# A change to a kernel

A Trainium2 kernel in raw Bass. Each change is traced through the code before it is run; then its result is given, and at the end why.

## The inputs

From the reference program:

~~~python
D_MODEL = 1024
BATCH = 1
SEQ = 256
DEPTH = 1
HEAD_DIM = 64
DIL_GROUPS = ((128, 1), (512, 4), (2048, 16))
N_DIL_GROUPS = 3
DIL_HEADS = 4
MOBA_HEADS = 8
MOBA_BLOCK = 256
MOBA_TOPK = 3
MOBA_Q_CHUNK = 16
N_SELF_HEADS = N_DIL_GROUPS * DIL_HEADS + MOBA_HEADS
REL_BUCKETS = 32
REL_MAX_DIST = 2048
N_MEM = 256
CROSS_HEADS = 4
CROSS_HEAD_DIM = 128
PEER_HEADS = 8
PEER_N_KEYS = 128
PEER_N_EXPERTS = PEER_N_KEYS * PEER_N_KEYS
PEER_KEY_DIM = 256
PEER_TOPK = 16
PEER_TOKEN_CHUNK = 128
RMS_EPS = 1e-6
NEG_INF = -1e30
DIL_WIDTH = N_DIL_GROUPS * 3 * DIL_HEADS * HEAD_DIM
MOBA_WIDTH = 3 * MOBA_HEADS * HEAD_DIM
GATE_WIDTH = 2 * D_MODEL
IN_COLS = DIL_WIDTH + MOBA_WIDTH + GATE_WIDTH
kernel_name = 'hybrid_dilated_moba_peer_layer'
_drawn_inputs = setup_inputs
def setup_inputs(seed: int = 0) -> dict:
    key = jax.random.key(seed)
    ks = jax.random.split(key, 20)
    f32 = jnp.float32
    D = D_MODEL
    def nrm(k, shape, scale):
        return jax.random.normal(k, shape, f32) * scale
    def gain(k, shape):
        return 1.0 + 0.05 * jax.random.normal(k, shape, f32)
    wa = DIL_HEADS * HEAD_DIM
    wb = MOBA_HEADS * HEAD_DIM
    wc = CROSS_HEADS * CROSS_HEAD_DIM
    return {
        'x': nrm(ks[0], (BATCH, SEQ, D), 1.0),
        'mem': nrm(ks[1], (BATCH, N_MEM, D), 1.0),
        'rel_bias': nrm(ks[2], (REL_BUCKETS, N_SELF_HEADS), 0.5),
        'g_mix': gain(ks[3], (DEPTH, D)),
        'w_in': nrm(ks[4], (DEPTH, D, IN_COLS), D ** -0.5),
        'b_gate': nrm(ks[5], (DEPTH, GATE_WIDTH), 0.02),
        'w_branch_a': nrm(ks[6], (DEPTH, wa, D), wa ** -0.5),
        'w_branch_b': nrm(ks[7], (DEPTH, wb, D), wb ** -0.5),
        'w_out': nrm(ks[8], (DEPTH, D, D), D ** -0.5),
        'g_cross': gain(ks[9], (DEPTH, D)),
        'g_mem': gain(ks[10], (DEPTH, D)),
        'w_q_cross': nrm(ks[11], (DEPTH, D, wc), D ** -0.5),
        'w_kv_cross': nrm(ks[12], (DEPTH, D, 2 * wc), D ** -0.5),
        'w_o_cross': nrm(ks[13], (DEPTH, wc, D), wc ** -0.5),
        'g_ffn': gain(ks[14], (DEPTH, D)),
        'w_q_peer': nrm(ks[15], (DEPTH, D, PEER_HEADS * PEER_KEY_DIM), D ** -0.5),
        'peer_sub_keys': nrm(ks[16], (DEPTH, 2, PEER_N_KEYS, PEER_KEY_DIM // 2), (PEER_KEY_DIM // 2) ** -0.5),
        'peer_u': nrm(ks[17], (DEPTH, PEER_N_EXPERTS, D), D ** -0.5),
        'peer_v': nrm(ks[18], (DEPTH, PEER_N_EXPERTS, D), 0.5),
        'g_final': gain(ks[19], (D,)),
    }
def setup_inputs(seed=0):
    import zlib
    import numpy as np
    out = dict(_drawn_inputs(seed))
    spreads = {}
    factors = {'b_gate': 5.849, 'g_cross': 2.932}
    for name, (base, spread) in spreads.items():
        noise = np.random.default_rng([zlib.crc32(name.encode()), seed]).standard_normal(out[name].shape)
        drawn = base * np.exp(spread * noise) if base else spread * noise
        out[name] = jnp.asarray(drawn.astype(out[name].dtype))
    for name, factor in factors.items():
        out[name] = (out[name] * factor).astype(out[name].dtype)
    return out
~~~

## The kernel

This version passes the check below. Parts that the changes do not touch are left out, as marked.

~~~python
from contextlib import ExitStack
import numpy as np
import concourse.bass as bass
from concourse import mybir
ALU = mybir.AluOpType
ACT = mybir.ActivationFunctionType
AX = mybir.AxisListType
F32 = mybir.dt.float32
F32R = mybir.dt.float32r
U32 = mybir.dt.uint32
P = 128
D = 1024
S = 256
TILES = S // P
CHUNKS = D // P
HEAD_DIM = 64
DIL_HEADS, DIL_GROUPS = 4, 3
MOBA_HEADS = 8
SELF_HEADS = DIL_HEADS * DIL_GROUPS + MOBA_HEADS
SOFTMAXES = DIL_HEADS + MOBA_HEADS
CROSS_HEADS, CROSS_DIM = 4, 128
PEER_HEADS, PEER_KEYS, TOPK = 8, 128, 16
EPS = 1e-6
MASKED = -1e30
LINE = 383
LINE_PAD = 384
LINE_COPIES = 16
BIAS_AFTER = [f"qkv{4 + a}" for a in range(P // LINE_COPIES)]
PAIR_ROWS = [(0, 1, 16), (1, 1, 8), (2, 1, 5), (3, 1, 4), (4, 1, 3), (5, 3, 2), (8, 8, 1)]
PAIRS = sum(n * w for _, n, w in PAIR_ROWS)
PANEL = 2048
PANELS = ([f"qkv{j}" for j in range(15)] + [f"gate{j}" for j in range(8)]
# ... lines 33 to 35 left out
RAW_RING = 2
SPLIT_RING = 3
RING = 8
GROUP = 2
DIAGS = 4
UNITS = TILES * PEER_HEADS
SLOTS = UNITS * TOPK
BUFFERS = 16
H_ROWS_OVER = 3
AHEAD = 2
SOFTMAX_AFTER = 6
QUERIES_FIRST = 3
SPLIT_AT_SLOT = 5
SPLIT_AFTER_GELU = 1
QUERY_AFTER_GROUP = 3
SCORES_AFTER_GROUP = 5
LAST_IN_TURN = PANELS.index("qpeer2")
QUERY_UNITS = PEER_HEADS - QUERIES_FIRST
ALL_FROM = QUERY_UNITS * TOPK
BANKS = 4
LOADED_EARLY = {"qpeer5": 6, "qpeer6": 7, "qpeer7": 8}
EARLY_BEHIND = {"kv0": "qpeer5", "kv1": "qpeer6", "qpeer2": "qpeer7"}
FIRST_BUFFERS = [0, 1, 2, 3, 4, 5, 9, 10, 11, 12, 13]
JOINS = {48: 6, 64: 7, ALL_FROM: 8, ALL_FROM + 1: 14, ALL_FROM + 2: 15}
def ring_order():
    waiting, user = list(FIRST_BUFFERS), {}
    buffers, before = [], []
    for n in range(ALL_FROM + TOPK):
        b = JOINS[n] if n in JOINS else waiting.pop(0)
        waiting.append(b)
        buffers.append(b)
        before.append(user.get(b))
        user[b] = n
    return buffers, before
BUFFER_OF_SLOT, SLOT_BEFORE = ring_order()
def split_place(n):
    return n % SPLIT_RING if n < LAST_IN_TURN else LAST_IN_TURN % SPLIT_RING
def panel_before(n):
    return n - SPLIT_RING if n <= LAST_IN_TURN else n - 1
def self_softmax_heads(r):
    if r < DIL_HEADS:
        return [g * DIL_HEADS + r for g in range(DIL_GROUPS)]
    return [DIL_HEADS * DIL_GROUPS + r - DIL_HEADS]
def self_slots(r):
    if r < DIL_HEADS:
        return [r * DIL_GROUPS + g for g in range(DIL_GROUPS)]
    return [DIL_HEADS * DIL_GROUPS + r - DIL_HEADS]
GATE_AFTER_SCORES = {3: 0, 7: 1}
GATE_AFTER_TURN = {1: 2, 3: 3, 5: 4, 7: 5, 9: 6, 11: 7}
def product_order():
    order = []
    def add(name, engine):
        order.append((name, engine))
# ... lines 89 to 138 left out
PRODUCTS = product_order()
PLACE = {name: n for n, (name, _) in enumerate(PRODUCTS)}
TAKER = {name: "dve" if e == "both" else e for name, e in PRODUCTS}
def taken_count(name):
    return sum(1 for other, _ in PRODUCTS[:PLACE[name] + 1] if TAKER[other] == TAKER[name])
def high_count(name):
    return sum(1 for _, e in PRODUCTS[:PLACE[name] + 1] if e == "both")
def last_product_of_panel(panel):
    return {"branch_a": "branchA3", "branch_b0": "branchB1", "branch_b1": "branchB3",
            "ocross0": "ocross0_1", "ocross1": "ocross1_1"}.get(panel, panel)
def build(nc, x_in, mem_in, rel_bias, panels, keys_in, experts, gain_cols, gain_rows, ident_in,
          onehot_in, mask_in, iota_in, out):
    with ExitStack() as ctx:
        def sb(name, shape, dt=F32):
            return ctx.enter_context(nc.sbuf_tensor(name, shape, dt))
        def sem(name):
            return ctx.enter_context(nc.semaphore(name))
        line_dram = nc.dram_tensor("line_scratch", [LINE_COPIES, SELF_HEADS, LINE_PAD], F32)
        x = sb("x", [P, TILES, D])
        raw = sb("raw", [P, RAW_RING, PANEL])
        with (nc.sbuf_tensor("w_hi", [P, SPLIT_RING, PANEL], F32R) as w_hi,
              nc.sbuf_tensor("w_lo", [P, SPLIT_RING, PANEL], F32R) as w_lo,
              nc.sbuf_tensor("o_hi", [P, CHUNKS, S], F32R) as o_hi,
              nc.sbuf_tensor("o_lo", [P, CHUNKS, S], F32R) as o_lo):
# ... lines 163 to 166 left out
        ident = sb("ident", [P, P])
# ... lines 168 to 171 left out
        qpT = sb("qpT", [P, 2, 2, S])
        work = sb("work", [P, TOPK * PAIRS])
        neg_max = sb("neg_max", [P, SOFTMAXES, TILES])
        row_max = sb("row_max", [P, SOFTMAXES, TILES])
        row_sum = sb("row_sum", [P, SOFTMAXES, TILES])
        row_inv = sb("row_inv", [P, SOFTMAXES, TILES])
        c_max = sb("c_max", [P, CROSS_HEADS, TILES])
        c_neg = sb("c_neg", [P, CROSS_HEADS, TILES])
        c_sum = sb("c_sum", [P, CROSS_HEADS, TILES])
        c_inv = sb("c_inv", [P, CROSS_HEADS, TILES])
        sumsq = sb("sumsq", [P, 5, TILES])
        meansq = sb("meansq", [P, 5, TILES])
        root = sb("root", [P, 5, TILES])
        rstd = sb("rstd", [P, 5, TILES])
        spare = sb("spare", [P, 1])
        key_cur = sb("key_cur", [P, 2, PEER_KEYS])
        key_rest = sb("key_rest", [P, 2, PEER_KEYS])
        ranked = sb("ranked", [P, 2, 2, TOPK])
        ranked_i = sb("ranked_i", [P, 2, TOPK], U32)
        pairs = sb("pairs", [P, 2, PAIRS])
        pairs_rest = sb("pairs_rest", [P, PAIRS])
        top = sb("top", [P, TOPK])
        top_at = sb("top_at", [P, TOPK], U32)
        top_atf = sb("top_atf", [P, TOPK])
        expert_f = sb("expert_f", [P, TOPK])
        expert = sb("expert", [P, AHEAD, TOPK], U32)
        neg_top = sb("neg_top", [P, 1])
        top_exp = sb("top_exp", [P, TOPK])
        top_sum = sb("top_sum", [P, 1])
        top_inv = sb("top_inv", [P, 1])
        gate = sb("gate", [P, AHEAD, TOPK])
        dots = sb("dots", [P, TOPK])
        acts = sb("acts", [P, TOPK])
        diag = sb("diag", [P, DIAGS, P])
        arena = sb("arena", [P, 22528])
        def part(at, *shape):
            n = int(np.prod(shape))
            flat = arena[:, at:at + n]
            if len(shape) == 1:
                return flat
            names = "abc"[:len(shape)]
            return flat.rearrange(f"p ({' '.join(names)}) -> p {' '.join(names)}",
                                  **{k: v for k, v in zip(names, shape)})
# ... lines 215 to 217 left out
        bias = part(7680, SELF_HEADS, S)
# ... lines 219 to 236 left out
        ring = part(0, RING, 2 * D)
        scores = arena[:, 16384:16384 + TILES * PEER_HEADS * 2 * PEER_KEYS]
        h_rows = part(20480, TILES, D)
        g_ffn_row = part(11264, D)
        g_final_row = raw[:, (len(PANELS) - 2) % RAW_RING, 0:D]
        LATE = [2 * SPLIT_RING, 2 * SPLIT_RING + 1] + [
            i * SPLIT_RING + j for j in range(SPLIT_RING) if j != split_place(LAST_IN_TURN) for i in range(2)] + [
            i * SPLIT_RING + split_place(LAST_IN_TURN) for i in range(2)]
        def at_buffer(b):
            return ring[:, b, :] if b < RING else late_ring[:, LATE[b - RING], :]
        def buffer_of(u, s):
            first = isinstance(u, int) and u < QUERY_UNITS
            return BUFFER_OF_SLOT[u * TOPK + s if first else ALL_FROM + s]
        def slot(u, s):
            return at_buffer(buffer_of(u, s))
        def landed_count(u, s):
            if isinstance(u, int) and u < QUERY_UNITS:
                n = u * TOPK + s
                return 16 * BUFFER_OF_SLOT[:n + 1].count(BUFFER_OF_SLOT[n])
            before = BUFFER_OF_SLOT[:ALL_FROM].count(BUFFER_OF_SLOT[ALL_FROM + s])
            return u * 16 + 16 * (before - QUERY_UNITS + 1)
        def raw_panel(n):
            name = PANELS[n]
            return at_buffer(LOADED_EARLY[name]) if name in LOADED_EARLY else raw[:, n % RAW_RING, :]
        ps = ctx.enter_context(nc.psum_tensor("ps", [P, BANKS, 512], F32))
        y = ctx.enter_context(nc.psum_tensor("y", [P, TILES, D], F32))
        first_in = sem("first_in")
        small_in = sem("small_in")
        x_loaded = [sem(f"x_loaded{t}") for t in range(TILES)]
        mem_loaded = sem("mem_loaded")
        panel_in = [sem(f"panel_in{i}") for i in range(RAW_RING)]
# ... lines 268 to 295 left out
        c_exp_ready = sem("c_exp_ready")
        c_inv_ready = sem("c_inv_ready")
        c_probs_ready = sem("c_probs_ready")
        h_rows_ready = sem("h_rows_ready")
        route_step = sem("route_step")
        top_ready = sem("top_ready")
        top_exp_ready = sem("top_exp_ready")
        gate_step = sem("gate_step")
        experts_ready = sem("experts_ready")
        slot_in = [sem(f"slot_in{i}") for i in range(BUFFERS)]
        slot_free = sem("slot_free")
        dots_ready = sem("dots_ready")
        acts_ready = sem("acts_ready")
        diag_ready = sem("diag_ready")
        final_ready = sem("final_ready")
        out_done = sem("out_done")
        def bank(name):
            return ps[:, PLACE[name] % BANKS, :]
        NORM = {"mix": 0, "mem": 1, "cross": 2, "ffn": 3, "final": 4}
        SMALL = 5
        def gate_pair(j):
            if j in GATE_AFTER_SCORES.values():
                return qpT[:, j, :, :]
            return gates[:, 2 * j:2 * j + 2, :]
        def merged(c):
            return gates[:, c:c + 2, :]
        def wait_apart(eng, semaphore, value):
            eng.wait_ge(semaphore, value)
            eng.nop(nofuse=True)
        block = ctx.enter_context(nc.Block())
        @block.sync
        def _(sp):
            def load_panel(n):
                if n >= RAW_RING:
                    sp.wait_ge(w_lo_ready, n - RAW_RING + 1)
                sp.dma_start(raw[:, n % RAW_RING, :], panels[n]).then_inc(panel_in[n % RAW_RING], 16)
            for t in range(TILES):
                sp.dma_start(x[:, t, :], x_in[0, t * P:(t + 1) * P, :]).then_inc(x_loaded[t], 16)
            sp.dma_start(ident[:], ident_in).then_inc(first_in, 16)
            sp.dma_start(gains[:], gain_cols).then_inc(first_in, 16)
            load_panel(0)
            load_panel(1)
            sp.dma_start(iota[:], iota_in).then_inc(small_in, 16)
            sp.dma_start(rel_sb[0:rel_bias.shape[0]], rel_bias).then_inc(small_in, 16)
            sp.dma_start(onehot[0:rel_bias.shape[0]], onehot_in).then_inc(small_in, 16)
            sp.dma_start(line_mask[0:SELF_HEADS], mask_in).then_inc(small_in, 16)
            sp.dma_start(keys_rows, keys_in.rearrange("p k c -> k p c")).then_inc(small_in, 16)
            sp.dma_start(mem_rows, mem_in.rearrange("b (t p) d -> p (b t) d", p=P)).then_inc(mem_loaded, 16)
            for n, name in enumerate(PANELS):
                if n < RAW_RING:
                    continue
                if name not in LOADED_EARLY:
                    load_panel(n)
                if name in EARLY_BEHIND:
                    early = EARLY_BEHIND[name]
                    last_use = "ocross1_1" if early == "qpeer7" else f"probs_t{SELF_HEADS - 1}"
                    sp.wait_ge(product_ready, PLACE[last_use] + 1)
                    sp.dma_start(raw_panel(PANELS.index(early)), panels[PANELS.index(early)]
                                 ).then_inc(early_in[early], 16)
                if name == "qkv2":
                    sp.wait_ge(taken["dve"], taken_count("line"))
                    sp.dma_start(line_dram.ap().rearrange("q h c -> h q c"),
                                 line[0:SELF_HEADS].unsqueeze(1).to_broadcast([SELF_HEADS, LINE_COPIES, LINE_PAD])
                                 ).then_inc(line_out, 16)
                if name in BIAS_AFTER:
                    a = BIAS_AFTER.index(name)
                    if a == 0:
                        sp.wait_ge(line_out, 16)
                    sp.dma_start(bias[a * LINE_COPIES:(a + 1) * LINE_COPIES, :, :],
                                 bass.AP(line_dram, P - 1 - a * LINE_COPIES,
                                         [[SELF_HEADS * LINE_PAD - 1, LINE_COPIES], [LINE_PAD, SELF_HEADS], [1, S]])
                                 ).then_inc(bias_in, 16)
                if name == "qcross0":
                    sp.wait_ge(merged_ready, CHUNKS // 2)
                    sp.dma_start(g_ffn_row, gain_rows[0:1].to_broadcast([P, D])).then_inc(rows_in, 16)
            sp.wait_ge(w_lo_ready, PANELS.index("qpeer4") + 1)
            sp.dma_start(g_final_row, gain_rows[1:2].to_broadcast([P, D])).then_inc(final_row_in, 16)
            for t in range(TILES):
                for half in range(2):
                    sp.wait_ge(final_ready, 2 * t + half + 1)
                    cols = slice(half * 512, (half + 1) * 512)
                    sp.dma_start(out[0, t * P:(t + 1) * P, cols], x[:, t, cols]).then_inc(out_done, 16)
            sp.wait_ge(out_done, 16 * 2 * TILES)
        @block.tensor
        def _(pe):
            def begin(name):
                n = PLACE[name]
                if n >= BANKS:
                    before = PRODUCTS[n - BANKS][0]
                    pe.wait_ge(taken[TAKER[before]], taken_count(before))
                return bank(name)
            def panel(name):
                n = PANELS.index(name)
                pe.wait_ge(w_lo_ready, n + 1)
                return w_hi[:, split_place(n), :], w_lo[:, split_place(n), :]
            def split_product(dst, stationary, moving, first, last):
                pe.matmul(dst, stationary[0], moving[0], start=first, stop=False)
                pe.matmul(dst, stationary[0], moving[1], start=False, stop=False)
                return pe.matmul(dst, stationary[1], moving[0], start=False, stop=last)
            def cut(pair, *index):
                return tuple(part[index] for part in pair)
            def turn(stage, xn):
                pe.wait_ge(xn_ready, NORM[stage] + 1)
                for c in range(4):
                    b = begin(f"turn_{stage}{c}")
                    for k in range(2):
                        for t in range(TILES):
                            mm = pe.transpose(b[:, k * S + t * P:k * S + (t + 1) * P],
                                              xn[:, t, (2 * c + k) * P:(2 * c + k + 1) * P], ident[:])
                    mm.then_inc(product_ready, 1)
            def channels_by_tokens(name, acts_t, stage=None):
                w = panel(name)
                b = begin(name)
                for blk in range(2):
                    for k in range(CHUNKS):
                        if stage and blk == 0 and k % 2 == 0:
                            all_taken(f"turn_{stage}{k // 2}")
                        at = k * S + blk * P
                        mm = split_product(b[:, blk * S:(blk + 1) * S], cut(w, slice(None), slice(at, at + P)),
                                           cut(acts_t, slice(None), k, slice(None)), k == 0, k == CHUNKS - 1)
                mm.then_inc(product_ready, 1)
            def tokens_by_channels(name, acts_t):
                w = panel(name)
                b = begin(name)
                for t in range(TILES):
                    for k in range(CHUNKS):
                        mm = split_product(b[:, t * S:(t + 1) * S],
                                           cut(acts_t, slice(None), k, slice(t * P, (t + 1) * P)),
                                           cut(w, slice(None), slice(k * S, (k + 1) * S)), k == 0, k == CHUNKS - 1)
                mm.then_inc(product_ready, 1)
            def all_taken(name):
                for e in ("act", "dve"):
                    count = sum(1 for other, _ in PRODUCTS[:PLACE[name] + 1] if TAKER[other] == e)
                    if count:
                        pe.wait_ge(taken[e], count)
            h_pair = (h_hi, h_lo)
            o = (o_hi, o_lo)
            pe.wait_ge(first_in, 32)
            turn("mix", mix_xn)
            pe.wait_ge(small_in, 16 * SMALL)
            nb = rel_bias.shape[0]
            b = begin("line")
            pe.matmul(b[0:SELF_HEADS, 0:LINE_PAD], rel_sb[0:nb], onehot[0:nb],
                      start=True, stop=True).then_inc(product_ready, 1)
            b = begin("keys")
            for p in range(2):
                mm = pe.transpose(b[:, p * P:(p + 1) * P], keys_rows[:, p, :], ident[:])
            mm.then_inc(product_ready, 1)
            for j in range(15):
                if j in VALUE_PANELS:
# ... lines 446 to 449 left out
            for r in range(SOFTMAXES):
                for s, head in zip(self_slots(r), self_softmax_heads(r)):
# ... lines 452 to 455 left out
                    pe.matmul(b[:, 0:P], q[:, 0:P], k[:, 0:P], start=True, stop=True)
                    pe.matmul(b[:, P:3 * P], q[:, P:S], k, start=True, stop=True).then_inc(product_ready, 1)
                if r in GATE_AFTER_SCORES:
                    channels_by_tokens(f"gate{GATE_AFTER_SCORES[r]}", h_pair)
            for r in range(SOFTMAXES + 1):
                if r < SOFTMAXES:
                    pe.wait_ge(probs_ready, r + 1)
                    for s in self_slots(r):
                        b = begin(f"probs_t{s}")
                        for i in range(3):
                            mm = pe.transpose(b[:, i * P:(i + 1) * P], probs[:, s, i * P:(i + 1) * P], ident[:])
                        mm.then_inc(product_ready, 1)
                if r in GATE_AFTER_TURN:
                    channels_by_tokens(f"gate{GATE_AFTER_TURN[r]}", h_pair)
                if r >= 1:
# ... lines 471 to 474 left out
                    for i, head in enumerate(heads):
# ... lines 476 to 478 left out
                        mm = pe.matmul(b[lo:lo + HEAD_DIM, P:S], v[:, 1, :], pt[:, S:3 * P],
                                       start=False, stop=(i == len(heads) - 1))
                    mm.then_inc(product_ready, 1)
            turn("mem", mem_rows)
            all_taken(f"self_o{SOFTMAXES - 1}")
            for branch, first_chunk, chunks in (("A", 0, 2), ("B", 2, 4)):
                for c in range(4):
# ... lines 486 to 488 left out
                    for i in range(2):
                        col = (2 * c + i) * P % width
                        for k in range(chunks):
                            at = k * width + col
                            mm = split_product(b[:, i * S:(i + 1) * S], cut(w, slice(None), slice(at, at + P)),
                                               cut(o, slice(None), first_chunk + k, slice(None)),
                                               k == 0, k == chunks - 1)
                    mm.then_inc(product_ready, 1)
            all_taken("turn_mem3")
            for j in range(2):
                channels_by_tokens(f"kv{j}", h_pair)
            pe.wait_ge(merged_ready, CHUNKS // 2)
            for j in range(4):
                tokens_by_channels(f"out{j}", o)
# ... lines 503 to 509 left out
            for n in range(CROSS_HEADS):
                b = begin(f"cross_score{n}")
                for t in range(TILES):
                    mm = pe.matmul(b[:, t * S:(t + 1) * S], qcT[:, n, t * P:(t + 1) * P], ckT[:, n, :],
                                   start=True, stop=True)
                mm.then_inc(product_ready, 1)
            for n in range(CROSS_HEADS + 1):
                if n < CROSS_HEADS:
                    b = begin(f"cross_probs_t{n}")
                    pe.wait_ge(c_probs_ready, n + 1)
                    for m in range(TILES):
                        for t in range(TILES):
                            mm = pe.transpose(b[:, m * S + t * P:m * S + (t + 1) * P],
                                              c_probs[:, n, t * S + m * P:t * S + (m + 1) * P], ident[:])
                    mm.then_inc(product_ready, 1)
                if n >= 1:
                    b = begin(f"cross_o{n - 1}")
                    all_taken(f"cross_probs_t{n - 1}")
                    for m in range(TILES):
                        mm = pe.matmul(b[:, 0:S], cV[:, m, (n - 1) * P:n * P],
                                       c_probsT[:, (n - 1) % 2, m * S:(m + 1) * S],
                                       start=(m == 0), stop=(m == TILES - 1))
                    mm.then_inc(product_ready, 1)
            all_taken(f"cross_o{CROSS_HEADS - 1}")
            for t in range(TILES):
                for j in range(2):
                    w = panel(f"ocross{j}")
                    b = begin(f"ocross{j}_{t}")
                    for k in range(CROSS_HEADS):
                        mm = split_product(b, cut(o, slice(None), k, slice(t * P, (t + 1) * P)),
                                           cut(w, slice(None), slice(k * 512, (k + 1) * 512)),
                                           k == 0, k == CROSS_HEADS - 1)
                    mm.then_inc(product_ready, 1)
            turn("ffn", ffn_xn)
            def use_group(u, t, g):
                pe.wait_ge(diag_ready, u * (TOPK // GROUP) + (g + 1))
                for s in range(g * GROUP, (g + 1) * GROUP):
                    row = slot(u, s)
                    for half in range(2):
                        at = D + half * 512
                        mm = pe.matmul(y[:, t, half * 512:(half + 1) * 512], diag[:, s % DIAGS, :],
                                       row[:, at:at + 512], start=False, stop=False,
                                       skip_group_check=True)
                    mm.then_inc(slot_free, 1)
            def start_output(t, half):
                pe.matmul(y[:, t, half * 512:(half + 1) * 512], ident[:],
                          x[:, t, half * 512:(half + 1) * 512], start=True, stop=False,
                          skip_group_check=True)
            def key_score(h):
                b = begin(f"key_score{h}")
                all_taken(f"qpeer{h}")
                for t in range(TILES):
                    for p in range(2):
                        mm = pe.matmul(b[:, (2 * t + p) * P:(2 * t + p + 1) * P],
                                       qpT[:, h % 2, p, t * P:(t + 1) * P], keysT[:, p, :],
                                       start=True, stop=True)
                mm.then_inc(product_ready, 1)
            for h in range(QUERIES_FIRST):
                channels_by_tokens(f"qpeer{h}", h_pair, "ffn" if h == 0 else None)
# ... lines 569 to 571 left out
                if h == 0:
                    start_output(0, 1)
                    start_output(1, 0)
                    start_output(1, 1)
            for u in range(QUERY_UNITS):
                later = QUERIES_FIRST + u
                for g in range(TOPK // GROUP):
                    use_group(u, 0, g)
                    if g == QUERY_AFTER_GROUP:
                        channels_by_tokens(f"qpeer{later}", h_pair)
                    if g == SCORES_AFTER_GROUP:
                        key_score(later)
            with pe.Fori(QUERY_UNITS, PEER_HEADS) as u:
                for g in range(TOPK // GROUP):
                    use_group(u, 0, g)
            with pe.Fori(PEER_HEADS, UNITS) as u:
                for g in range(TOPK // GROUP):
                    use_group(u, 1, g)
        @block.scalar
        def _(act):
            split = [0]
            def split_panel(n):
                if PANELS[n] in LOADED_EARLY:
                    act.wait_ge(early_in[PANELS[n]], 16)
                else:
                    act.wait_ge(panel_in[n % RAW_RING], 16 * (n // RAW_RING + 1))
                if n >= SPLIT_RING:
                    act.wait_ge(product_ready, PLACE[last_product_of_panel(PANELS[panel_before(n)])] + 1)
                nc.scalar.copy(w_hi[:, split_place(n), :], raw_panel(n)).then_inc(w_hi_ready, 1)
                split[0] += 1
            def pace(name):
                while split[0] <= min(PANELS.index(name) + 2, len(PANELS) - 1):
                    split_panel(split[0])
            def take(name):
                act.wait_ge(product_ready, PLACE[name] + 1)
                return bank(name)
            def took(instruction):
                instruction.then_inc(taken["act"], 1)
            def squares(stage, rows):
                n = NORM[stage]
                for t in range(TILES):
                    if stage == "mix":
                        act.wait_ge(x_loaded[t], 16)
                    nc.scalar.activation(y[:, t, :], rows[:, t, :], ACT.Square,
                                         accum_out=sumsq[:, n, t:t + 1]).then_inc(sumsq_ready, 1)
            def roots(stage):
                n = NORM[stage]
                act.wait_ge(meansq_ready, n + 1)
                nc.scalar.activation(root[:, n, :], meansq[:, n, :], ACT.Sqrt).then_inc(root_ready, 1)
            def load_sqrt_table():
                nc.scalar.activation(spare[:, 0:1], row_sum[:, 0, 0:1], ACT.Sqrt)
            def turned(stage, dst, gain):
                for c in range(4):
                    b = take(f"turn_{stage}{c}")
                    for k in range(2):
                        i = nc.scalar.activation(dst[:, 2 * c + k, :], b[:, k * S:(k + 1) * S], ACT.Copy,
                                                 scale=gains[:, gain + 2 * c + k:gain + 2 * c + k + 1])
                    i.then_inc(high_ready, 1)
# ... lines 630 to 645 left out
            def take_gate(j):
                pace(f"gate{j}")
                b = take(f"gate{j}")
                for k in range(2):
                    at = 2 * j + k
                    i = nc.scalar.activation(gate_pair(j)[:, k, :], b[:, k * S:(k + 1) * S], ACT.Tanh,
                                             bias=half_b[:, at:at + 1], scale=0.5)
                took(i)
# ... lines 654 to 715 left out
            for t in range(TILES):
                act.wait_ge(taken["dve"], taken_count(f"ocross1_{t}"))
                nc.scalar.activation(y[:, t, :], x[:, t, :], ACT.Square,
                                     accum_out=sumsq[:, NORM["ffn"], t:t + 1]).then_inc(sumsq_ready, 1)
                pace("ocross1")
            roots("ffn")
            turned("ffn", h_hi, 3 * CHUNKS)
            def expert_softmax(n):
                act.wait_ge(top_ready, n)
                nc.scalar.activation(top_exp[:], top[:], ACT.Exp, bias=neg_top[:, 0:1],
                                     accum_out=top_sum[:, 0:1]).then_inc(top_exp_ready, 1)
            def gelu(u, g):
                act.wait_ge(dots_ready, u * (TOPK // GROUP) + (g + 1))
                nc.scalar.activation(acts[:, g * GROUP:(g + 1) * GROUP], dots[:, g * GROUP:(g + 1) * GROUP],
                                     ACT.Gelu).then_inc(acts_ready, 1)
            by_unit = scores.rearrange("p (t h k) -> p t h k", t=TILES, h=PEER_HEADS)
            def take_query(h):
                b = take(f"qpeer{h}")
                took(nc.scalar.copy(qpT[:, h % 2, :, :].rearrange("p a b -> p (a b)"), b))
            def take_scores(h):
                b = take(f"key_score{h}")
                took(nc.scalar.copy(by_unit[:, :, h, :], b.rearrange("p (t k) -> p t k", t=TILES)))
# ... lines 738 to 743 left out
            for u in range(QUERY_UNITS):
# ... lines 745 to 753 left out
                take_scores(later)
            with act.Fori(QUERY_UNITS, UNITS - AHEAD) as u:
                for g in range(TOPK // GROUP):
                    gelu(u, g)
                    if g == SOFTMAX_AFTER:
                        expert_softmax(u + AHEAD + 1)
            for g in range(TOPK // GROUP):
                gelu(UNITS - 2, g)
            def final_squares(t):
                nc.scalar.activation(x[:, t, :], y[:, t, :], ACT.Square,
                                     accum_out=sumsq[:, NORM["final"], t:t + 1]).then_inc(sumsq_ready, 1)
                act.wait_ge(meansq_ready, NORM["final"] + t + 1)
                nc.scalar.activation(root[:, NORM["final"], t:t + 1], meansq[:, NORM["final"], t:t + 1],
                                     ACT.Sqrt).then_inc(root_ready, 1)
            act.wait_ge(slot_free, PEER_HEADS * TOPK)
            final_squares(0)
            for g in range(TOPK // GROUP):
                gelu(UNITS - 1, g)
            load_sqrt_table()
            act.wait_ge(slot_free, UNITS * TOPK)
            final_squares(1)
        @block.vector
        def _(dve):
            def take(name):
                dve.wait_ge(product_ready, PLACE[name] + 1)
                return bank(name)
            def took(instruction):
                instruction.then_inc(taken["dve"], 1)
            split = [0]
            def split_panel(n):
                dve.wait_ge(w_hi_ready, n + 1)
                nc.vector.tensor_tensor(w_lo[:, split_place(n), :], raw_panel(n),
                                        w_hi[:, split_place(n), :].bitcast(F32), ALU.subtract
                                        ).then_inc(w_lo_ready, 1)
                split[0] += 1
            def pace(name):
                while split[0] <= min(PANELS.index(name) + 2, len(PANELS) - 1):
                    split_panel(split[0])
            def inverse_roots(stage):
                n = NORM[stage]
                dve.wait_ge(sumsq_ready, TILES * (n + 1))
                nc.vector.tensor_scalar(meansq[:, n, :], sumsq[:, n, :], 1.0 / D, EPS, ALU.mult, ALU.add
                                        ).then_inc(meansq_ready, 1)
                dve.wait_ge(root_ready, n + 1)
                nc.vector.reciprocal(rstd[:, n, :], root[:, n, :]).then_inc(rstd_ready, 1)
                dve.wait_ge(rstd_ready, n + 1)
            def normalise(stage, rows, xn):
                inverse_roots(stage)
                for t in range(TILES):
                    i = nc.vector.tensor_scalar(xn[:, t, :], rows[:, t, :], rstd[:, NORM[stage], t:t + 1], None,
                                                ALU.mult)
                i.then_inc(xn_ready, 1)
            def turned(stage, hi, lo, gain):
                for c in range(4):
                    b = take(f"turn_{stage}{c}")
                    dve.wait_ge(high_ready, high_count(f"turn_{stage}{c}"))
                    for k in range(2):
                        n = 2 * c + k
                        i = nc.vector.scalar_tensor_tensor(lo[:, n, :], b[:, k * S:(k + 1) * S],
                                                           gains[:, gain + n:gain + n + 1],
                                                           hi[:, n, :].bitcast(F32), ALU.mult, ALU.subtract)
                    took(i)
            normalise("mix", x, mix_xn)
            dve.wait_ge(first_in, 32)
            nc.vector.tensor_scalar(half_b[:], gains[:, 32:48], 0.5, None, ALU.mult).then_inc(half_b_ready, 1)
            split_panel(0)
            turned("mix", h_hi, h_lo, CHUNKS)
# ... lines 821 to 828 left out
            def self_inverse(r):
                dve.wait_ge(exp_ready, r + 1)
                nc.vector.reciprocal(row_inv[:, r, :], row_sum[:, r, :]).then_inc(row_inv_ready, 1)
            dve.wait_ge(bias_in, 16 * (P // LINE_COPIES))
            for r in range(SOFTMAXES):
# ... lines 834 to 900 left out
            for h in range(CROSS_HEADS + 2):
                if h < CROSS_HEADS:
                    dve.wait_ge(taken["act"], taken_count(f"cross_score{h}"))
                    nc.vector.reciprocal(c_inv[:, h, :], c_sum[:, h, :]).then_inc(c_inv_ready, 1)
                    dve.wait_ge(c_inv_ready, h + 1)
                    for t in range(TILES):
# ... lines 907 to 929 left out
            STEPS = 14
            def after_step(u, k):
                wait_apart(dve, route_step, u * STEPS + k)
            def route_step_of(u, k, parity):
# ... lines 934 to 979 left out
                elif k == 9:
                    after_step(u, 9)
                    nc.vector.max(top[:, 8:16], pairs_rest[:])
                    nc.vector.tensor_scalar(neg_top[:], top[:, 0:1], -1.0, None, ALU.mult).then_inc(route_step, 1)
                elif k == 10:
                    after_step(u, 10)
# ... lines 986 to 1006 left out
            def route(u):
                for k in range(16):
                    route_step_of(u, k, u % AHEAD)
            def gate_weights(u, parity):
                dve.wait_ge(top_exp_ready, u + 1)
                nc.vector.reciprocal(top_inv[:], top_sum[:]).then_inc(gate_step, 1)
                dve.wait_ge(gate_step, u * 2 + 1)
                nc.vector.tensor_scalar(gate[:, parity, :], top_exp[:], top_inv[:, 0:1], None, ALU.mult
                                        ).then_inc(gate_step, 1)
            def weights_diag(u, g, parity):
                dve.wait_ge(acts_ready, u * (TOPK // GROUP) + (g + 1))
                if g == 0:
                    dve.wait_ge(gate_step, u * 2 + 2)
                if not isinstance(u, int) or u or g * GROUP >= DIAGS - GROUP:
                    dve.wait_ge(slot_free, u * TOPK + (GROUP * (g + 1) - DIAGS))
                for s in range(g * GROUP, (g + 1) * GROUP):
                    i = nc.vector.tensor_scalar(diag[:, s % DIAGS, :], ident[:], acts[:, s:s + 1],
                                                gate[:, parity, s:s + 1], ALU.mult, ALU.mult)
                i.then_inc(diag_ready, 1)
            def dot(u, t, s):
                dve.wait_ge(slot_in[buffer_of(u, s)], landed_count(u, s))
                row = slot(u, s)[:, 0:D]
                i = nc.vector.tensor_tensor_reduce(row, row, h_rows[:, t, :], 1.0, 0.0, ALU.mult,
                                                   ALU.add, dots[:, s:s + 1])
                if s % GROUP == GROUP - 1:
                    i.then_inc(dots_ready, 1)
            def use_unit(u, t, parity, late_query=None, routed=True):
                for s in range(TOPK):
                    dot(u, t, s)
                    if s % GROUP == 0 and s > 0:
                        weights_diag(u, s // GROUP - 1, parity)
                    if s == SPLIT_AT_SLOT and late_query is not None:
                        split_panel(PANELS.index(f"qpeer{late_query}"))
                    if routed:
                        route_step_of(u + AHEAD, s, parity)
                weights_diag(u, TOPK // GROUP - 1, parity)
                if routed:
                    gate_weights(u + AHEAD, parity)
            route(0)
            dve.wait_ge(rows_in, 16)
            dve.wait_ge(xn_ready, NORM["ffn"] + 1)
            for t in range(TILES):
                i = nc.vector.tensor_tensor(h_rows[:, t, :], ffn_xn[:, t, :], g_ffn_row, ALU.mult)
# ... lines 1050 to 1059 left out
            use_unit(UNITS - 2, 1, 0, routed=False)
            def finish(t):
                n = NORM["final"]
                dve.wait_ge(sumsq_ready, TILES * n + t + 1)
                nc.vector.tensor_scalar(meansq[:, n, t:t + 1], sumsq[:, n, t:t + 1], 1.0 / D, EPS, ALU.mult, ALU.add
                                        ).then_inc(meansq_ready, 1)
                dve.wait_ge(root_ready, n + t + 1)
                nc.vector.reciprocal(rstd[:, n, t:t + 1], root[:, n, t:t + 1]).then_inc(rstd_ready, 1)
                dve.wait_ge(rstd_ready, n + t + 1)
                for half in range(2):
                    cols = slice(half * 512, (half + 1) * 512)
                    nc.vector.scalar_tensor_tensor(x[:, t, cols], y[:, t, cols], rstd[:, n, t:t + 1],
                                                   g_final_row[:, cols], ALU.mult, ALU.mult
                                                   ).then_inc(final_ready, 1)
            dve.wait_ge(final_row_in, 16)
            finish(0)
            use_unit(UNITS - 1, 1, 1, routed=False)
            finish(1)
        @block.gpsimd
        def _(pool):
            for r in range(SOFTMAXES):
                pool.wait_ge(row_inv_ready, r + 1)
                s0, n = self_slots(r)[0], len(self_slots(r))
                for t in range(TILES):
                    pr = probs[:, s0:s0 + n, t * P:t * P + (t + 1) * P]
                    i = nc.gpsimd.tensor_scalar(pr, pr, row_inv[:, r, t:t + 1], None, ALU.mult)
                i.then_inc(probs_ready, 1)
            for j in range(8):
                pool.wait_ge(taken["act"], taken_count(f"gate{j}"))
                g = gate_pair(j)
                nc.gpsimd.tensor_scalar(g, g, 0.5, 0.5, ALU.mult, ALU.add).then_inc(gates_ready, 1)
            for c in range(4):
                pool.wait_ge(taken["dve"], taken_count(f"branchB{c}"))
                m = merged(2 * c)
                nc.gpsimd.tensor_tensor(m, m, gates[:, CHUNKS + 2 * c:CHUNKS + 2 * c + 2, :], ALU.add
                                        ).then_inc(merged_sum, 1)
            for c in range(4):
                pool.wait_ge(merged_hi, c + 1)
                nc.gpsimd.tensor_tensor(o_lo[:, 2 * c:2 * c + 2, :], merged(2 * c),
                                        o_hi[:, 2 * c:2 * c + 2, :].bitcast(F32), ALU.subtract
                                        ).then_inc(merged_ready, 1)
            def issue(u, s, parity):
                nc.gpsimd.indirect_dma_start(
                    out=slot(u, s), out_offset=None, in_=experts,
                    in_offset=bass.IndirectOffsetOnAxis(ap=expert[:, parity, s:s + 1], axis=0),
                ).then_inc(slot_in[buffer_of(u, s)], 16)
            for u in range(QUERY_UNITS):
                pool.wait_ge(experts_ready, u + 1)
                for s in range(TOPK):
                    n = u * TOPK + s
                    if n == H_ROWS_OVER:
                        pool.wait_ge(h_rows_ready, 1)
                    if n == FIRST_BUFFERS.index(10):
                        pool.wait_ge(product_ready, PLACE["qpeer1"] + 1)
                    if n in JOINS:
                        early = [name for name in LOADED_EARLY if LOADED_EARLY[name] == JOINS[n]][0]
                        pool.wait_ge(w_lo_ready, PANELS.index(early) + 1)
                    if SLOT_BEFORE[n] is not None:
                        wait_apart(pool, slot_free, SLOT_BEFORE[n] + 1)
                    issue(u, s, u % AHEAD)
            def gather_unit(u, parity, new_buffers=0):
                pool.wait_ge(experts_ready, u + 1)
                for s in range(TOPK):
                    if s >= new_buffers:
                        wait_apart(pool, slot_free, u * TOPK + (s + 1 - BUFFERS))
                    issue(u, s, parity)
            pool.wait_ge(product_ready, PLACE[f"qpeer{PEER_HEADS - 1}"] + 1)
            gather_unit(QUERY_UNITS, QUERY_UNITS % AHEAD, len([n for n in JOINS if n >= ALL_FROM]))
            with pool.Fori(QUERY_UNITS + 1, UNITS, AHEAD) as u:
                for k in range(AHEAD):
                    gather_unit(u + k, (QUERY_UNITS + 1 + k) % AHEAD)
VALUE_PANELS = {2, 5, 8, 13, 14}
def copy_kv(copy, j, b, ckT, cV):
    if j < 2:
        return copy(ckT[:, 2 * j:2 * j + 2, :].rearrange("p a b -> p (a b)"), b)
    return copy(cV[:, :, (j - 2) * S:(j - 1) * S], b.rearrange("p (t c) -> p t c", t=TILES))
def copy_qkv(copy, j, b, qT, kT, vv):
    if j < 9:
        kind, four = j % 3, j // 3
    else:
        kind, four = (j - 9) // 2, 3 + (j - 9) % 2
    if kind == 2:
        return copy(vv[:, :, four * S:(four + 1) * S], b.rearrange("p (t c) -> p t c", t=TILES))
    dst = (qT, kT)[kind]
    return copy(dst[:, 2 * four:2 * four + 2, :].rearrange("p a b -> p (a b)"), b)
def self_o_high(copy, r, b, o_hi):
    lo = HEAD_DIM * (r % 2)
    return copy(o_hi[lo:lo + HEAD_DIM, r // 2, :], b[lo:lo + HEAD_DIM, 0:S])
def self_o_low(tensor_tensor, r, b, o_hi, o_lo):
    lo = HEAD_DIM * (r % 2)
    return tensor_tensor(o_lo[lo:lo + HEAD_DIM, r // 2, :], b[lo:lo + HEAD_DIM, 0:S],
                         o_hi[lo:lo + HEAD_DIM, r // 2, :].bitcast(F32), ALU.subtract)
def distance_buckets():
    n = np.arange(S)
    nf = np.maximum(n, 1).astype(np.float32)
    large = 16 + (np.log(nf / np.float32(16)) / np.float32(np.log(128.0)) * np.float32(16)).astype(np.int32)
    return np.where(n < 16, n, np.minimum(large, 31))
# ... lines 1157 to 1160 left out
    for at in range(LINE):
# ... lines 1162 to 1171 left out
    return np.eye(P, dtype=np.float32), onehot, mask, iota
def column_panels(w, width=256):
    k, n = w.shape
    return w.reshape(k // P, P, n // width, width).transpose(2, 1, 0, 3).reshape(n // width, P, k // P * width)
def kernel(**inputs):
# ... lines 1177 to 1188 left out
    ident, onehot, mask, iota = shape_constants()
# ... lines 1190 to 1198 left out
    args = [nc.dram_tensor(k, v.shape, mybir.dt.from_np(v.dtype), kind="ExternalInput").ap()
            for k, v in arrays.items()]
    out = nc.dram_tensor("out", a["x"].shape, F32, kind="ExternalOutput").ap()
# ... lines 1202 to 1205 left out
~~~

## The check

Each version is built for the chip and then run in the instruction-level simulator with its race detector on. The run must end, and the outputs must be finite and agree with the reference within bounds. A version can fail by a data race, a semaphore race, a deadlock, NaN or inf, wrong values, a read of memory that it has not written, or a refusal by the build. The simulator fills memory that was never written with NaN and refuses most reads of bytes that still belong to an earlier tile.

## Change 1, to the kernel above

~~~diff
--- before.py
+++ after.py
@@ -184,6 +184,7 @@
         root = sb("root", [P, 5, TILES])
         rstd = sb("rstd", [P, 5, TILES])
         spare = sb("spare", [P, 1])
+        half_sq = sb("half_sq", [P, 3])
         key_cur = sb("key_cur", [P, 2, PEER_KEYS])
         key_rest = sb("key_rest", [P, 2, PEER_KEYS])
         ranked = sb("ranked", [P, 2, 2, TOPK])
@@ -249,6 +250,8 @@
             return BUFFER_OF_SLOT[u * TOPK + s if first else ALL_FROM + s]
         def slot(u, s):
             return at_buffer(buffer_of(u, s))
+        last_squares = slot(UNITS - 1, 0)[:, 0:D]
+        gained = slot(UNITS - 1, 1)[:, 0:D]
         def landed_count(u, s):
             if isinstance(u, int) and u < QUERY_UNITS:
                 n = u * TOPK + s
@@ -308,6 +311,16 @@
         acts_ready = sem("acts_ready")
         diag_ready = sem("diag_ready")
         final_ready = sem("final_ready")
+        last_dot = sem("last_dot")
+        last_act = sem("last_act")
+        last_diag = sem("last_diag")
+        first_half_summed = sem("first_half_summed")
+        half_sq_ready = sem("half_sq_ready")
+        first_sq_ready = sem("first_sq_ready")
+        last_root_ready = sem("last_root_ready")
+        last_rstd_ready = sem("last_rstd_ready")
+        scaled_by_gain = sem("scaled_by_gain")
+        last_scaled = sem("last_scaled")
         out_done = sem("out_done")
         def bank(name):
             return ps[:, PLACE[name] % BANKS, :]
@@ -370,11 +383,10 @@
                     sp.dma_start(g_ffn_row, gain_rows[0:1].to_broadcast([P, D])).then_inc(rows_in, 16)
             sp.wait_ge(w_lo_ready, PANELS.index("qpeer4") + 1)
             sp.dma_start(g_final_row, gain_rows[1:2].to_broadcast([P, D])).then_inc(final_row_in, 16)
-            for t in range(TILES):
-                for half in range(2):
-                    sp.wait_ge(final_ready, 2 * t + half + 1)
-                    cols = slice(half * 512, (half + 1) * 512)
-                    sp.dma_start(out[0, t * P:(t + 1) * P, cols], x[:, t, cols]).then_inc(out_done, 16)
+            for n, (t, half) in enumerate(((0, 0), (0, 1), (1, 0))):
+                sp.wait_ge(final_ready, n + 1)
+                cols = slice(half * 512, (half + 1) * 512)
+                sp.dma_start(out[0, t * P:(t + 1) * P, cols], x[:, t, cols]).then_inc(out_done, 16)
             sp.wait_ge(out_done, 16 * 2 * TILES)
         @block.tensor
         def _(pe):
@@ -584,9 +596,21 @@
             with pe.Fori(QUERY_UNITS, PEER_HEADS) as u:
                 for g in range(TOPK // GROUP):
                     use_group(u, 0, g)
-            with pe.Fori(PEER_HEADS, UNITS) as u:
+            with pe.Fori(PEER_HEADS, UNITS - 1) as u:
                 for g in range(TOPK // GROUP):
                     use_group(u, 1, g)
+            for g in range(TOPK // GROUP - 1):
+                use_group(UNITS - 1, 1, g)
+            for s in range(TOPK - GROUP, TOPK):
+                pe.wait_ge(last_diag, s - (TOPK - GROUP) + 1)
+                row = slot(UNITS - 1, s)
+                for half in range(2):
+                    at = D + half * 512
+                    mm = pe.matmul(y[:, 1, half * 512:(half + 1) * 512], diag[:, s % DIAGS, :],
+                                   row[:, at:at + 512], start=False, stop=False, skip_group_check=True)
+                    if s == TOPK - 1 and half == 0:
+                        mm.then_inc(first_half_summed, 1)
+                mm.then_inc(slot_free, 1)
         @block.scalar
         def _(act):
             split = [0]
@@ -767,11 +791,28 @@
                                      ACT.Sqrt).then_inc(root_ready, 1)
             act.wait_ge(slot_free, PEER_HEADS * TOPK)
             final_squares(0)
-            for g in range(TOPK // GROUP):
+            for g in range(TOPK // GROUP - 1):
                 gelu(UNITS - 1, g)
+            for s in range(TOPK - GROUP, TOPK):
+                act.wait_ge(last_dot, s - (TOPK - GROUP) + 1)
+                nc.scalar.activation(acts[:, s:s + 1], dots[:, s:s + 1], ACT.Gelu).then_inc(last_act, 1)
             load_sqrt_table()
+            act.wait_ge(first_half_summed, 1)
+            nc.scalar.activation(last_squares[:, 0:512], y[:, 1, 0:512], ACT.Square, scale=D ** -0.5,
+                                 accum_out=half_sq[:, 0:1]).then_inc(half_sq_ready, 1)
             act.wait_ge(slot_free, UNITS * TOPK)
-            final_squares(1)
+            nc.scalar.activation(last_squares[:, 512:D], y[:, 1, 512:D], ACT.Square, scale=D ** -0.5,
+                                 accum_out=half_sq[:, 1:2]).then_inc(half_sq_ready, 1)
+            act.wait_ge(half_sq_ready, 2)
+            act.wait_ge(first_sq_ready, 1)
+            nc.scalar.activation(root[:, NORM["final"], 1:2], half_sq[:, 1:2], ACT.Sqrt, bias=half_sq[:, 2:3]
+                                 ).then_inc(last_root_ready, 1)
+            act.wait_ge(last_rstd_ready, 1)
+            act.wait_ge(scaled_by_gain, 2)
+            nc.scalar.activation(x[:, 1, 512:D], gained[:, 512:D], ACT.Copy, scale=rstd[:, NORM["final"], 1:2]
+                                 ).then_inc(last_scaled, 1)
+            act.wait_ge(last_scaled, 1)
+            act.dma_start(out[0, P:S, 512:D], x[:, 1, 512:D]).then_inc(out_done, 16)
         @block.vector
         def _(dve):
             def take(name):
@@ -1028,8 +1069,15 @@
                 row = slot(u, s)[:, 0:D]
                 i = nc.vector.tensor_tensor_reduce(row, row, h_rows[:, t, :], 1.0, 0.0, ALU.mult,
                                                    ALU.add, dots[:, s:s + 1])
-                if s % GROUP == GROUP - 1:
+                if isinstance(u, int) and u == UNITS - 1 and s >= TOPK - GROUP:
+                    i.then_inc(last_dot, 1)
+                elif s % GROUP == GROUP - 1:
                     i.then_inc(dots_ready, 1)
+            def last_weight_diag(s):
+                dve.wait_ge(last_act, s - (TOPK - GROUP) + 1)
+                dve.wait_ge(slot_free, (UNITS - 1) * TOPK + s - DIAGS + 1)
+                nc.vector.tensor_scalar(diag[:, s % DIAGS, :], ident[:], acts[:, s:s + 1], gate[:, 1, s:s + 1],
+                                        ALU.mult, ALU.mult).then_inc(last_diag, 1)
             def use_unit(u, t, parity, late_query=None, routed=True):
                 for s in range(TOPK):
                     dot(u, t, s)
@@ -1073,8 +1121,29 @@
                                                    ).then_inc(final_ready, 1)
             dve.wait_ge(final_row_in, 16)
             finish(0)
-            use_unit(UNITS - 1, 1, 1, routed=False)
-            finish(1)
+            for s in range(TOPK):
+                if s == TOPK - 1:
+                    last_weight_diag(s - 1)
+                dot(UNITS - 1, 1, s)
+                if s % GROUP == 0 and s > 0:
+                    weights_diag(UNITS - 1, s // GROUP - 1, 1)
+            last_weight_diag(TOPK - 1)
+            n = NORM["final"]
+            dve.wait_ge(first_half_summed, 1)
+            nc.vector.tensor_tensor(gained[:, 0:512], y[:, 1, 0:512], g_final_row[:, 0:512], ALU.mult
+                                    ).then_inc(scaled_by_gain, 1)
+            dve.wait_ge(half_sq_ready, 1)
+            nc.vector.tensor_scalar(half_sq[:, 2:3], half_sq[:, 0:1], EPS, None, ALU.add
+                                    ).then_inc(first_sq_ready, 1)
+            dve.wait_ge(slot_free, UNITS * TOPK)
+            nc.vector.tensor_tensor(gained[:, 512:D], y[:, 1, 512:D], g_final_row[:, 512:D], ALU.mult
+                                    ).then_inc(scaled_by_gain, 1)
+            dve.wait_ge(last_root_ready, 1)
+            nc.vector.reciprocal(rstd[:, n, 1:2], root[:, n, 1:2]).then_inc(last_rstd_ready, 1)
+            dve.wait_ge(last_rstd_ready, 1)
+            dve.wait_ge(scaled_by_gain, 1)
+            nc.vector.tensor_scalar(x[:, 1, 0:512], gained[:, 0:512], rstd[:, n, 1:2], None, ALU.mult
+                                    ).then_inc(final_ready, 1)
         @block.gpsimd
         def _(pool):
             for r in range(SOFTMAXES):
~~~

### Trace

**Step 1. The hunks in order.**
- `half_sq` is a new SBUF tensor, [P, 3].
- `last_squares` and `gained` name columns 0:D of `slot(UNITS - 1, 0)` and `slot(UNITS - 1, 1)`.
- Ten semaphores are added, `last_dot` to `last_scaled`.
- SP stores three output blocks instead of four.
- PE's last loop ends at unit 14. Unit 15 is unrolled, slots 14 and 15 wait on `last_diag`, and `first_half_summed` is raised after slot 15, half 0.
- ACT runs Gelu on the last two slots singly, squares the two halves of `y[:, 1, :]`, takes the root, scales the second half and stores it.
- `dot` raises `last_dot` for slots 14 and 15 of unit 15. `last_weight_diag` is new.
- DVE replaces `use_unit(UNITS - 1, ...)` and `finish(1)` with an unrolled loop and a tail that reads `y[:, 1, :]`.

**Step 2. Which buffers do the two aliases name, and who last held them?** `UNITS - 1` is 15, not below `QUERY_UNITS` = 5, so the index is `ALL_FROM + s`. JOINS gives 8 for s=0 and 14 for s=1. These are `LATE[0]` = 6 and `LATE[6]`, distinct places. The definition of `late_ring` lies in left-out lines, so whether the early call finds it bound is not shown. PE reads only `row[:, at:at + 512]` from D upward, so columns 0:D belong to the gather and to `dot`, which writes its product there. `gather_unit` ends at unit 15, so no later gather lands. Both aliases are written after `first_half_summed`, which follows the dots through Gelu, diag and matmul. The SBUF side closes.

**Step 3. Do the last two slots deadlock?** At s=14 DVE runs `dot`, raising `last_dot` to 1, then `weights_diag(15, 6, 1)`, which waits for `acts_ready` 15*8+7 = 127. ACT reaches 127 from `range(TOPK // GROUP - 1)`, whose last `dots_ready` value is 127, raised by slot 13. At s=15 `last_weight_diag(14)` waits for `last_act` 1 and `slot_free` 240+14-4+1 = 251, meaning slots 0 to 10 of unit 15; slot 10 was the last user of `diag[:, 2, :]`. PE reaches that in group 5, whose `diag_ready` is 126. Then `dot` 15 raises `last_dot` to 2, and the last diag waits for `slot_free` 252, slot 11, the previous user of place 3. PE takes group 6 at `diag_ready` 127 and the last slots at `last_diag` 1 and 2. No cycle appears, and both diag overwrites are covered.

**Step 4. Are the small scratch columns safe?** `acts[:, 14:15]` was read by unit 14's final `weights_diag`. It precedes `dot` 14 of unit 15 on DVE, and ACT waits for that dot's increment. `dots[:, 14:15]` was read by ACT's Gelu of unit 14 before DVE passed the corresponding `acts_ready` wait. The gate values are covered by the `gate_step` wait inside `weights_diag` at g=0.

**Step 5. Do the output counts add up?** `finish(0)` raises `final_ready` twice and the tail once, so SP's third wait, for 3, is met. Three SP stores and one ACT store give 4*16 = 64, equal to `16 * 2 * TILES`. A mixed partial value of `out_done` is never waited on. ACT's store waits for `last_scaled`, attached to the activation that writes `x[:, 1, 512:D]`. It closes.

**Step 6. Is the arithmetic the same?** `scale=D ** -0.5` inside Square gives y²/1024, so the two sums add to the mean. `half_sq[:, 2:3]` is the first sum plus EPS, and Sqrt adds it as bias after `half_sq_ready` 2 and `first_sq_ready` 1. Each half is y * gain * rstd, as in `finish`. `half_sq` columns 0 and 1 are written before use by accumulator outputs and column 2 by DVE. Values agree up to rounding.

**Step 7. Does the new tail order the SBUF hand-offs?** ACT waits for `scaled_by_gain` 2 before reading `gained[:, 512:D]`, and for `last_rstd_ready` before reading `rstd`. DVE waits for `last_root_ready` before its reciprocal and for `last_rstd_ready` and `scaled_by_gain` before its own product. The two x halves are disjoint. Each semaphore has one incrementing engine, apart from `out_done`, so no ambiguous wait appears.

**Step 8. What happens on the PSUM banks of `y[:, 1, :]`?** `y` is [P, 2, 1024] fp32, so each 512-column half is 2 KiB, one bank. PE raises `first_half_summed` on half 0 of slot 15 and then writes only half 1, another bank. Early reads of half 0 therefore do not meet PE.

ACT and DVE remain. After `act.wait_ge(first_half_summed, 1)` ACT reads `y[:, 1, 0:512]` on all partitions. After `dve.wait_ge(first_half_summed, 1)` DVE reads the same 512 columns. Does anything order them? DVE's `half_sq_ready` wait stands after its read, and ACT has no wait on `scaled_by_gain` before its Square. Nothing orders this pair.

**Step 9. Is the second half separated?** ACT issues its second Square after `slot_free` 256. DVE waits for `half_sq_ready` 1, which is only the first Square, then for the same 256, and reads `y[:, 1, 512:D]`. ACT's wait for `scaled_by_gain` 2 comes after this Square. The pair is unordered too, and both are released by one event.

**Step 10. Do two reads matter?** The bytes are not changed, so an ordinary read/write race is absent. The Trainium skill's page "PSUM — Partial Sum Buffer" states, however, that two different engines on one bank and quadrant at once collide, ScalarE read with VectorE read included, and that colliding readers mostly receive wrong data. Both reads span every quadrant. The removed path ordered them: `final_squares(1)` completed its Square, and DVE waited for the sum and the root before touching `y[:, 1, :]`. In the printed `turned` pair DVE likewise waits for `high_ready` before reading the bank that ACT read. The replacement drops that separation twice.

**Step 11. Weighing.** Counts, buffers, scratch hand-offs and values hold on the printed lines. The first fault to be met is the unordered ACT and DVE pair on the bank of `y[:, 1, 0:512]`, repeated on the next bank. The forecast is a PSUM bank conflict reported as a data race. The remaining doubt is whether the detector counts a pair of reads.

Verdict before the run: it fails with a data race (chance of passing: 35 in 100).

### Result

The version failed with a data race.

~~~text
PsumBankConflict: PSUM bank conflict (core 0): Activation READ(y) and the earlier DVE READ(y) both use PSUM bank 6, partitions 0-31, and nothing orders them: the earlier instruction is DVE instruction #1553 and engine Activation is only synchronized with DVE instructions through #1552.
Prior Instruction I-6146 : DVE TensorTensor wait:S[first_half_summed]>=1 out=[dt.float32@late_ring_set+2048:[[16384, 128], [1, 512]]] in=[dt.float32@y_set+1024:[[2048, 128], [1, 512]], dt.float32@raw_set:[[4096, 128], [1, 512]]] op=AluOpType.mult  update:S[scaled_by_gain]++1
Current Instruction I-3872 : ACT Activation wait:S[first_half_summed]>=1 out=[dt.float32@late_ring_set+12288:[[16384, 128], [1, 512]], dt.float32@half_sq_set:[[3, 128], [1, 1]]] in=[dt.float32@y_set+1024:[[2048, 128], [1, 512]], 0, 0.03125, 0] func=ActivationFunctionType.Square  update:S[half_sq_ready]++1
~~~

## Trying a fix

Steps 8 and 9 found it: bank 6 is `y[:, 1, 0:512]`, DVE #1553 (I-6146) the gain product, I-3872 the first Square. A repair can put each DVE product behind its half's Square, through `half_sq_ready` 1 and 2; that order closes no wait cycle.

~~~diff
--- before.py
+++ after.py
@@ -1131,10 +1131,11 @@
             n = NORM["final"]
             dve.wait_ge(first_half_summed, 1)
+            dve.wait_ge(half_sq_ready, 1)
             nc.vector.tensor_tensor(gained[:, 0:512], y[:, 1, 0:512], g_final_row[:, 0:512], ALU.mult
                                     ).then_inc(scaled_by_gain, 1)
-            dve.wait_ge(half_sq_ready, 1)
             nc.vector.tensor_scalar(half_sq[:, 2:3], half_sq[:, 0:1], EPS, None, ALU.add
                                     ).then_inc(first_sq_ready, 1)
             dve.wait_ge(slot_free, UNITS * TOPK)
+            dve.wait_ge(half_sq_ready, 2)
             nc.vector.tensor_tensor(gained[:, 512:D], y[:, 1, 512:D], g_final_row[:, 512:D], ALU.mult
                                     ).then_inc(scaled_by_gain, 1)
~~~

Each Square completes before DVE reads the same bank, so both pairs are ordered. ACT reaches its second Square without waiting for DVE; only afterwards does it need `first_sq_ready` and `scaled_by_gain`, which DVE then supplies, so no deadlock follows. No count or space changes. The remaining risk is a second fault in the tail that the first stop hid, such as a hand-off through left-out lines; it weighs little. Chance of passing: 88 in 100.

The patched version passed the check.

The run confirms that both pairs of reads are now ordered and that the new waits close no cycle; the patched version was not run on a chip. It cures the fault. It gives up running each gain product beside the Square of the same half, which the shared bank forbids anyway. ACT's two Squares could instead have waited for `scaled_by_gain` 1 and 2. Neither new wait was tested alone, so the run does not prove the second one needed.

## Why change 1 failed

The deciding rule, in the Trainium skill's "PSUM — Partial Sum Buffer", is that two engines may not use one bank and quadrant at once, reads included. Before the change, `final_squares(1)` and `finish(1)` kept DVE off the rows until the sum and the root were ready. A chip would likely be harmed: one event releases both reads, and overlapping ScalarE and VectorE reads mostly return wrong data there.

The trace in hindsight. Steps 8 and 9 decided it, and step 10 supplied the rule; all three hold. The recounted values hold too: 127 for group 6, 251 and 252 for the last diags, 64 for `out_done`. Step 2 left open whether `late_ring` was bound, since its definition is left out; the message shows a built program using it, at +2048 and +12288. The doubt of step 11, whether the detector counts a pair of reads, is settled: it does. The second pair, on `y[:, 1, 512:D]`, was not reached by the message; the patched version orders it through `half_sq_ready` 2.

To carry over. When a serial tail is split so that ScalarE and VectorE start from one semaphore, check each PSUM bank that both use: accesses by two different engines to one bank and quadrant must be ordered, two reads included, even though no byte changes.
